# A change to a kernel

A Trainium2 kernel in raw Bass. Each change is traced through the code before it is run; then its result is given, and at the end why.

## The inputs

From the reference program:

~~~python
D_MODEL = 1024
BATCH = 1
SEQ = 256
DEPTH = 2
HEAD_DIM = 64
ROPE_THETA = 10000.0
EPS = 1e-6
Q_BLOCK = 128
A_HEADS = 4
MOBA_BLOCK = 256
MOBA_TOPK = 3
B_HEADS = 8
B_KV_HEADS = 2
WINDOW = 128
C_HEADS = 4
C_HALF = HEAD_DIM // 2
N_BRANCH = 3
D_FF = 2816
CONV_W = 3
A_W = A_HEADS * HEAD_DIM
B_QW = B_HEADS * HEAD_DIM
B_KVW = B_KV_HEADS * HEAD_DIM
C_W = C_HEADS * HEAD_DIM
IN_SIZES = (A_W, A_W, A_W, B_QW, B_KVW, B_KVW, C_W, C_W, C_W, N_BRANCH * D_MODEL)
IN_COLS = sum(IN_SIZES)
SPLIT_POINTS = tuple(np.cumsum(IN_SIZES)[:-1].tolist())
DEPTH_2 = 4
N_MIXERS = 3
RET_HEADS = 4
RET_DK = D_MODEL // RET_HEADS
RET_DV = 2 * RET_DK
RET_CHUNK = 128
GN_EPS = 1e-5
LRU_WIDTH = (5 * D_MODEL) // 4
LRU_BLOCKS = 10
LRU_BLOCK_DIM = LRU_WIDTH // LRU_BLOCKS
CONV_WIDTH = 4
LRU_C = 8.0
MLA_HEADS = 8
MLA_NOPE = 128
MLA_ROPE = 64
MLA_V = 128
MLA_Q_RANK = 384
MLA_KV_RANK = 256
ATTN_BLOCK = 128
D_FF_2 = 4 * D_MODEL
ROPE_BASE = 10000.0
LN_EPS = 1e-5
RMS_EPS = 1e-6
def setup_inputs(seed=0):
    out = dict(first_inputs(seed))
    for name, value in second_inputs(seed + 1).items():
        if name != "x":
            out[name + "_2"] = value
    return out
def setup_inputs(seed=0):
    import zlib
    import numpy as np
    out = dict(_drawn_inputs(seed))
    spreads = {}
    factors = {'qn_a': 8.0,
     'kn_a': 8.0,
     'qn_b': 8.0,
     'kn_b': 8.0,
     'sinks': 7.847,
     'qn_c': 4.759,
     'kn_c': 4.295,
     'subln': 4.365,
     'mlp_norm': 3.463,
     'conv_b': 5.791,
     'ret_gn_g_2': 8.0,
     'lru_conv_b_2': 8.0,
     'lru_b_a_2': 8.0,
     'lru_b_x_2': 8.0,
     'mla_q_norm_2': 8.0,
     'mla_kv_norm_2': 8.0,
     'mla_w_uq_2': 3.663}
    for name, (base, spread) in spreads.items():
        noise = np.random.default_rng([zlib.crc32(name.encode()), seed]).standard_normal(out[name].shape)
        drawn = base * np.exp(spread * noise) if base else spread * noise
        out[name] = __import__('jax').numpy.asarray(drawn.astype(out[name].dtype))
    for name, factor in factors.items():
        out[name] = (out[name] * factor).astype(out[name].dtype)
    return out
~~~

## The kernel

This version passes the check below. Parts that the changes do not touch are left out, as marked.

~~~python
from contextlib import ExitStack
import numpy as np
import concourse.bass as bass
from concourse import mybir
ALU = mybir.AluOpType
ACT = mybir.ActivationFunctionType
F32 = mybir.dt.float32
F32R = mybir.dt.float32r
I32 = mybir.dt.int32
AX = mybir.AxisListType.X
P = 128
S = 256
TT = S // P
D = 1024
DT = D // P
DEPTH = 2
ROWS_DMAS = 5 * DEPTH
HD = 64
EPS = 1e-6
LN_EPS = 1e-5
ALPHA = (2.0 * 4) ** 0.25
A_H, B_H, B_KV, C_H = 4, 8, 2, 4
# ... lines 23 to 34 stand in the diff
NSLOT, SLOT = 5, 2048
AHEAD = 3
NBANK = 4
# ... lines 38 to 49 left out
PF = 192
G_RET, G_LCW, G_LCB, G_BA, G_BX, G_LAM, G_QN, G_KN = 0, 32, 72, 82, 92, 102, 112, 115
G_ALL = 117
NORMS = 8
TAIL, HALVES = 3, 2
T_QA, T_KA, T_QB, T_KB, T_QC, T_KC, T_SUB = 0, 64, 128, 192, 256, 288, 320
T_SINK, T_L = 384, 392
T_ALL = 520
def shape_constants():
# ... lines 59 to 66 left out
    for dim, cc, ss in ((HD, C_CC64, C_SS64), (32, C_CC32, C_SS32)):
# ... lines 68 to 70 left out
        for t in range(TT):
            rows = slice(t * P, (t + 1) * P)
# ... lines 73 to 109 left out
def plan():
    slots, banks, tabs, his = Ring(NSLOT), Ring(NBANK), Ring(1), Ring(1)
    def rows(name, tt):
        for h in range(HALVES):
            banks.take(name, (tt, h))
            his.take(name, (tt, h))
    def bank(name, ns, hi=False):
        for n in ns:
            banks.take(name, n)
            if hi:
                his.take(name, n)
# ... lines 121 to 135 stand in the diff
                bank(f"g{L}", [n])
        gate([0, 1])
# ... lines 138 to 168 left out
        slot(f"w_p{L}", [3])
        bank(f"m{L}", range(8, 12))
# ... lines 171 to 181 stand in the diff
            slot(f"up{L}", [(n, 0), (n, 1)])
            bank(f"up{L}", [(n, 0)])
# ... lines 184 to 186 left out
            if n < 9:
                slot(f"down{L}", [n])
# ... lines 189 to 199 stand in the diff
            slot(f"w1_{n}", [s])
            bank(f"w1_{n}", [s])
# ... lines 202 to 205 left out
        for s in range(1, 16):
            his.take(f"hid{n}", s)
# ... lines 208 to 224 stand in the diff
            bank(k + "o", [2 * h, 2 * h + 1])
            for c in (16 + 2 * h, 17 + 2 * h):
# ... lines 227 to 230 left out
    def layer_norm(n):
        tabs.take("ln", n, weight=32)
    retention(0)
# ... lines 234 to 247 stand in the diff
    tabs.take("lg", 0, weight=32)
    bank("lg", range(10))
# ... lines 250 to 294 left out
def build(nc, I, out):
    slots, banks, tabs, his = plan()
    with ExitStack() as ctx:
# ... lines 298 to 302 left out
        wlo = [sb(f"slot_lo_{r}", SLOT, dt=F32R) for r in range(NSLOT)]
        whi = [sb(f"slot_hi_{r}", SLOT, dt=F32R) for r in range(NSLOT)]
        raw = [nc.alloc_sbuf_tensor_at(f"slot{r}", [P, SLOT], F32, offset=base + r * SLOT * 4) for r in range(NSLOT)]
# ... lines 306 to 310 left out
        par = sb("par", DEPTH, PF)
# ... lines 312 to 319 left out
        bank = [ctx.enter_context(nc.psum_tensor(f"bank{r}", [P, 512], F32)) for r in range(NBANK)]
        acc = ctx.enter_context(nc.psum_tensor("acc", [P, TT, D], F32))
        def area(at, *shape):
            n = int(np.prod(shape))
            a = arena[:, at:at + n]
            if len(shape) == 2:
                return a.rearrange("p (a b) -> p a b", b=shape[1])
            if len(shape) == 3:
                return a.rearrange("p (a b c) -> p a b c", b=shape[1], c=shape[2])
            return a
# ... lines 330 to 343 left out
        tmab = [area(13312 + i * 1280, TT, 640) for i in range(2)]
        sqb = area(11264, TT, 640)
        y1 = xn
# ... lines 347 to 353 stand in the diff
        rq = area(0, 8, S)
        rk = area(2048, 8, S)
        ro = area(0, TT, 2048)
        rtm = area(4096, 4, 512)
        rv = area(6144, TT, 2048)
# ... lines 359 to 376 left out
        def parts(i, at, j, jat, *shape):
# ... lines 378 to 381 left out
        hT = parts(0, 0, 0, 2048, DT, S)
# ... lines 383 to 396 left out
        bank_read = [sem(f"bank_read{r}") for r in range(NBANK)]
# ... lines 398 to 403 left out
        V = {n: sem(n) for n in names}
        block = ctx.enter_context(nc.Block())
        def full(eng, u):
            eng.wait_ge(bank_full[u.r], u.uses + 1)
# ... lines 408 to 414 left out
            def ahead(self, u):
                self.upto(u.seq + AHEAD)
        def evacuated(eng, u):
            eng.wait_ge(bank_read[u.r], u.uses + 2)
        @block.sync
        def _(sp):
            def load(u, *moves):
                sp.wait_ge(slot_free[u.r], u.uses + 1)
                for dst, src in moves:
                    sp.dma_start(dst, src).then_inc(slot_full[u.r], 16)
            def columns(w, c, n=256, k=8):
                def at(r):
# ... lines 427 to 439 stand in the diff
            sp.dma_start(ident, I["consts"][:, C_ID:C_ID + P]).then_inc(V["ident_loaded"], 16)
            gain(0, "attn_norm", 0)
# ... lines 442 to 450 stand in the diff
                        if L:
                            sp.wait_ge(V["xn_ready"], 8)
# ... lines 453 to 461 left out
                put(slots[f"w_p{L}", 1], rows(of("w_pb"), 0))
                put(slots[f"w_p{L}", 2], rows(of("w_pb"), 256))
# ... lines 464 to 473 stand in the diff
                    gain(0, "attn_norm", 1)
                for s in range(9, 12):
                    put(slots[f"down{L}", s], rows(of("w_down"), (s - 1) * 256))
            for at, n, src in ((G_RET, 32, I["ret_gn_g_2"].rearrange("n (f p) -> (n f) p", p=P)),
# ... lines 478 to 484 left out
                sp.dma_start(grow[at:at + n, :], src).then_inc(V["grows_loaded"], 16)
            def layer_norm(n):
                u = tabs["ln", n]
                sp.wait_ge(V["tab_free"], u.uses + 1)
                for k, w in enumerate(("ln_g_2", "ln_b_2")):
                    sp.dma_start(tab[:, k * D:(k + 1) * D],
                                 I[w][n // 2, n % 2, :].rearrange("(o d) -> o d", o=1).to_broadcast([P, D]))\
# ... lines 492 to 509 stand in the diff
                for c in range(16, 24):
                    put(slots[k + "w", c], columns(w, c * 256))
                for c in range(8):
                    if c == 4:
                        layer_norm(6 if n else 0)
# ... lines 515 to 521 stand in the diff
                    for o, w in ((lwa, "lru_w_a_2"), (lwx, "lru_w_x_2")):
                        sp.dma_start(o, I[w][0].rearrange("n d e -> d n e")).then_inc(V["tab_full"], 16)
# ... lines 524 to 531 left out
            def part(u, per, at, w, c, n):
# ... lines 533 to 540 left out
            for i in range(4):
                u, w = slots["muq", i], I["mla_w_uq_2"][0]
                c0, c1 = (2 * i) * (NOPE + ROPE), (2 * i + 1) * (NOPE + ROPE)
# ... lines 544 to 559 left out
        def _(pe):
            done = []
            def mm(o, w, m, start=True, stop=True, inc=None, transpose=False):
                if transpose:
                    i = nc.tensor.transpose(o, w, ident)
                else:
                    i = nc.tensor.matmul(o, w, m, start=start, stop=stop)
                if inc is not None:
                    i.then_inc(inc, 1)
                elif done:
                    i.then_inc(done.pop(0), 1)
            def product(o, ws, ms, start, stop, inc=None):
                for i, (a, b) in enumerate(((0, 0), (0, 1), (1, 0))):
                    mm(o, ws(a), ms(b), start and i == 0, stop and i == 2, inc if i == 2 else None)
            def freed(u):
                done.append(slot_free[u.r])
# ... lines 576 to 581 left out
            def arrived(u):
                pe.wait_ge(slot_lo[u.r], u.uses + 1)
# ... lines 584 to 587 left out
            def open_bank(u):
                pe.wait_ge(bank_read[u.r], u.uses + 1)
                return bank[u.r], bank_full[u.r]
# ... lines 591 to 597 left out
            def token_major(u, b):
                arrived(u)
                o, end = open_bank(b)
# ... lines 601 to 606 stand in the diff
                    pe.wait_ge(ready, count + HALVES * tt + h + 1)
                    o, end = open_bank(banks[name, (tt, h)])
                    for j in range(4):
# ... lines 610 to 616 stand in the diff
                        turned(1)
                    for i, (u, b) in enumerate(pairs):
                        if tt == 0:
                            arrived(u)
                            opened[i] = open_bank(b)
                        o, end = opened[i]
                        token_rows(u, o, tt, end if tt else None,
# ... lines 624 to 635 stand in the diff
                    for k in range(DT):
                        product(o[:, j * S:(j + 1) * S], lambda i: w[i][:, k, j * P:(j + 1) * P],
# ... lines 638 to 661 left out
            def tail(us, lhs, ready, turned):
                for tt in range(TT):
                    for i, u in enumerate(us):
                        last = i == TAIL - 1
# ... lines 666 to 672 left out
            def project(name, n, lhs, ready, turned):
                def of(c):
                    return lambda i: lhs[i][:, 2 * c:2 * c + 2, :]
# ... lines 676 to 702 left out
            def softmax_scores(name, ms, pairs):
                for m in ms:
                    o, end = open_bank(banks[name, m])
                    ab = pairs(m)
                    for tt in range(TT):
                        c0, n = tt * P, (tt + 1) * P
# ... lines 709 to 722 left out
            def ln_turned(n):
                return lambda tt: rows_turned(f"ln{n}", x, tt, V["ln_scaled"], 4 * n)
            def x_turned(tt):
                rows_turned("x0", x, tt, V["x_halves"], 0)
            for L in range(DEPTH):
# ... lines 728 to 734 stand in the diff
                    for i in range(DEPTH):
# ... lines 736 to 743 stand in the diff
                def pairs(m):
                    if m < 4:
# ... lines 746 to 756 left out
                def probs(g, js, first):
# ... lines 758 to 761 left out
                    for j in range(len(js)):
                        src = sc1[:, g % 2, j if g < 3 else 2 * j, :]
# ... lines 764 to 807 left out
                for b, (ks, cs) in enumerate((((0, 1), (0,)), ((2, 3, 4, 5), (1, 2)), ((6, 7), (3,)))):
# ... lines 809 to 822 left out
                    for c in cs:
# ... lines 824 to 863 stand in the diff
                    for i, (kt, q0, c0, nq) in enumerate(((0, 0, 0, S), (1, P, S, P))):
# ... lines 865 to 872 stand in the diff
                        o, end = open_bank(banks[k + "o", 2 * h + tt])
                        weighted(o[:, :], rsd[:, h, :], lambda kt: rv[:, kt, h * RDV:(h + 1) * RDV], tt, end)
# ... lines 875 to 878 left out
                    transposes(banks[k + "t", i], ro, 2 * i)
# ... lines 880 to 891 stand in the diff
                o, end = open_bank(banks["lg", f])
                mm(o[:, 0:S], lwa[:, f, :], lu[:, f, :])
                mm(o[:, S:2 * S], lwx[:, f, :], lu[:, f, :], inc=end)
            done.append(V["tab_free"])
            for c in range(6, 10):
                two_tiles(slots["lw", c], banks["lw", c])
# ... lines 898 to 904 stand in the diff
                product(o[:, 0:S], lambda i: w[i][:, k, P:2 * P],
                        lambda i: hT[i][:, k, :], k == 0, k == DT - 1, end if k == DT - 1 else None)
# ... lines 907 to 912 left out
            for i in range(4):
# ... lines 914 to 921 left out
                if i % 2 == 0:
                    turned, turned_end = open_bank(banks["mq", 4 + i // 2])
# ... lines 924 to 982 left out
        SP, SPA, SPE, SPZ, SPZ2, SPQ = 384, 394, 404, 414, 424, 434
        BN, MV, LVAR, LSTD, LR = 444, 480, 488, 490, 492
        C_SSQ, C_VAR, C_STD, C_R = 496, 500, 504, 508
# ... lines 986 to 988 left out
        def sm(g, k, tt=None, j=None):
# ... lines 990 to 1015 left out
        def chunk_parts(c):
            where = {0: [(qk, 0)], 1: [(qk, 256)], 2: [(v1, V1A)], 3: [(qk, 512)], 4: [(qk, 768)],
# ... lines 1018 to 1023 stand in the diff
            def copy(o, i, u, func=ACT.Copy, **kw):
                return A(o, i, func, **kw).then_inc(bank_read[u.r], 1)
            def split(u):
                act.wait_ge(slot_full[u.r], u.fills)
                A(whi[u.r][:, 0:u.cols], raw[u.r][:, 0:u.cols], ACT.Copy).then_inc(slot_hi[u.r], 1)
            weights = Splitter(split)
            for tt in range(TT):
                act.dma_start(x[:, tt, :], I["x"][0, tt * P:(tt + 1) * P, :]).then_inc(V[f"x_loaded{tt}"], 16)
            for i in range(DEPTH):
                taps = I["conv_w"][i].rearrange("j (f p) -> (j f) p", p=P)
                for dst, src in ((prows[0:8, i, 0, :], I["attn_norm"][i].rearrange("(f p) -> f p", p=P)),
# ... lines 1035 to 1038 left out
                    act.dma_start(dst, src).then_inc(V["rows_loaded"], 16)
            act.dma_start(posi[:, :], I["positions_2"].to_broadcast([P, S])).then_inc(V["pos_loaded"], 16)
            for r in range(NBANK):
                act.sem_inc(bank_read[r], 1)
            def roots_next():
                A(col(JUNK), col(LEPS), ACT.Sqrt)
            def hi_rows(name, tt):
                for h in range(HALVES):
                    u = banks[name, (tt, h)]
                    full(act, u)
                    A(hT[0][:, 4 * h:4 * h + 4, tt * P:(tt + 1) * P], bank[u.r][:, :].rearrange("p (a s) -> p a s", s=P),
                      ACT.Copy).then_inc(V["hi_out"], 1)
            def back_copies(name, keys):
# ... lines 1052 to 1058 stand in the diff
                    if n:
                        act.wait_ge(V["x_ready"], 2 * (n - 1) + tt + 1)
                    else:
                        act.wait_ge(V[f"x_loaded{tt}"], 16)
                    A(xn[:, tt, :], x[:, tt, :], ACT.Square, accum_out=col(N_SSQ + tt)).then_inc(V["x_squared"], 1)
                    act.wait_ge(V["var_ready"], 2 * n + tt + 1)
                    A(col(N_STD + tt), col(N_VAR + tt), ACT.Sqrt).then_inc(V["std_ready"], 1)
# ... lines 1066 to 1068 left out
            def exps(maxed, probs, g, count, scale, sc, sink=False):
# ... lines 1070 to 1072 left out
                for tt in range(TT):
                    c0, c1 = tt * P, (2 * tt + 1) * P
# ... lines 1075 to 1085 left out
            for L in range(DEPTH):
# ... lines 1087 to 1089 left out
                def squares(k, o, c, n, h0, nh, chunks):
                    for chunk in chunks:
                        evacuated(act, banks[f"qkv{L}", chunk])
# ... lines 1093 to 1112 stand in the diff
                    full(act, u)
                    copy(gat[:, 2 * n:2 * n + 2, :], bank[u.r][:, :].rearrange("p (a s) -> p a s", s=S), u,
                         func=ACT.Sigmoid)
                def turned(js, g):
                    for i, j in enumerate(js):
                        u = banks[f"pt{L}", j]
                        full(act, u)
                        copy(pt1[:, g % 2, i, :], bank[u.r][:, 0:MAP], u)
# ... lines 1121 to 1129 left out
                for g, (js, gs) in enumerate((((0, 1, 2, 3), (4, 5)), ((4, 5, 6, 7), (6,)), ((8, 9, 10, 11), (7,)),
# ... lines 1131 to 1133 left out
                    if g == 0:
                        act.wait_ge(V["lam_in"], L + 1)
                        A(col(LAM_E, 2), col(LAM, 2), ACT.Exp).then_inc(V["lam_exp"], 1)
# ... lines 1137 to 1182 left out
            def copies(name, k, dst, func=ACT.Copy):
                u = banks[name, k]
                full(act, u)
                copy(dst, bank[u.r][:, :].rearrange("p (a s) -> p a s", s=dst.shape[-1]), u, func=func)
            def layer_norm(n, last=False):
                roots_next()
                for tt in range(TT):
# ... lines 1190 to 1192 left out
                    A(col(LSTD + tt), col(LSSQ + tt), ACT.Sqrt, scale=1.0 / D, bias=col(LEPS)).then_inc(V["ln_std"], 1)
                    if not last:
                        hi_rows(f"ln{n}", tt)
            def mlp(n):
                w1, w2 = f"w1_{n}", f"w2_{n}"
                def step(s, n):
# ... lines 1199 to 1207 left out
                    A(hid[0][:, s % 3, :, :], hq[:, s % 3, :, :], ACT.Copy).then_inc(V["hi_out"], 1)
# ... lines 1209 to 1212 left out
            def project(name, n):
                for c in range(n - 1):
# ... lines 1215 to 1231 stand in the diff
                    A(col(LSTD, 2), col(LVAR, 2), ACT.Sqrt).then_inc(V["gn_std"], 1)
                    copies(k + "w", 16 + 2 * h, rg[:, 4 * h:4 * h + 2, :], ACT.Silu)
                    weights.ahead(slots[k + "w", 17 + 2 * h])
                    copies(k + "w", 17 + 2 * h, rg[:, 4 * h + 2:4 * h + 4, :], ACT.Silu)
                for i in range(8):
                    evacuated(act, banks[k + "t", i])
                    A(ryT[0][:, 2 * i:2 * i + 2, :], rg[:, 2 * i:2 * i + 2, :], ACT.Copy).then_inc(V["hi_out"], 1)
                project(k + "wo", 8)
            act.wait_ge(V["angles_ready"], 1)
            A(trig[:, :, :], trig[:, :, :], ACT.Sin).then_inc(V["trig_ready"], 1)
# ... lines 1242 to 1246 left out
            weights.ahead(slots["r0wo", 7])
            mlp(0)
# ... lines 1249 to 1256 stand in the diff
                    f = 2 * c + j
                    i = A(lu[:, f, :], bank[u.r][:, j * S:(j + 1) * S], ACT.Identity,
                          scale=parg[:, G_LCW + 30 + f:G_LCW + 31 + f], bias=parg[:, G_LCB + f:G_LCB + f + 1])
                i.then_inc(V["conv_scaled"], 1)
# ... lines 1261 to 1268 left out
            for g in range(2):
# ... lines 1270 to 1274 left out
                A(lr[:, fs, :], la[:, fs, :], ACT.Square).then_inc(V["lru_exp"], 1)
                weights.ahead(slots["lw", 7 + g])
            for g in range(2):
                fs = slice(5 * g, 5 * g + 5)
                act.wait_ge(V["lru_ratio"], g + 1)
                A(lth[:, fs, :], lth[:, fs, :], ACT.Sqrt).then_inc(V["lru_root"], 1)
# ... lines 1281 to 1283 left out
            for g in range(2):
                fs = slice(5 * g, 5 * g + 5)
                act.wait_ge(V["lru_product"], g + 1)
                A(lyT[0][:, fs, :], lr[:, fs, :], ACT.Copy).then_inc(V["hi_out"], 1)
# ... lines 1288 to 1302 left out
            for i, (c0, n) in enumerate(((0, QR), (QR, KVR))):
                for tt in range(TT):
                    last = A(mcsq[:, tt, c0:c0 + n], mc[:, tt, c0:c0 + n], ACT.Square, accum_out=col(C_SSQ + 2 * i + tt))
# ... lines 1306 to 1339 left out
        def _(dve):
            T, TS, TTO = nc.vector.tensor_copy, nc.vector.tensor_scalar, nc.vector.tensor_tensor
            STT, RED = nc.vector.scalar_tensor_tensor, nc.vector.tensor_reduce
# ... lines 1343 to 1424 left out
            def angles(s):
                rows, even, odd = trig[:, :, :], trig[:, 0:4:2, :], trig[:, 1:4:2, :]
# ... lines 1427 to 1451 left out
                if s == 9:
                    d()
                    TS(rows, ang, 3.1415925, -3.1415925, ALU.min, ALU.max).then_inc(V["angles_ready"], 1)
            d()
            for L in range(DEPTH):
# ... lines 1457 to 1469 left out
                    nc.vector.reciprocal(per_head(K_R, h0, nh), per_head(K_STD, h0, nh))
                    d()
# ... lines 1472 to 1478 stand in the diff
                            params_out()
                            dve.wait_ge(V["loaded"], 16)
# ... lines 1481 to 1543 left out
                def values(g, js):
                    u, nh = banks[f"y{L}", g], len(js)
                    full(dve, u)
                    c = (0, 256, 512, 768, 896)[g]
                    for tt in range(TT):
                        r = sm(g, 4, tt)
                        if g >= 3:
                            r = r.rearrange("p (h c) -> p h c", c=2)[:, :, 0]
                        last = TTO(y1[:, tt, c:c + nh * HD].rearrange("p (h n) -> p h n", n=HD),
                                   bank[u.r][:, tt * nh * HD:(tt + 1) * nh * HD].rearrange("p (h n) -> p h n", n=HD),
                                   spread(r, nh, HD), ALU.mult)
                    last.then_inc(bank_read[u.r], 1)
# ... lines 1556 to 1661 left out
            def copies(name, k, dst):
                u = banks[name, k]
                full(dve, u)
                T(dst, bank[u.r][:, :].rearrange("p (a s) -> p a s", s=dst.shape[-1])).then_inc(bank_read[u.r], 1)
# ... lines 1666 to 1741 left out
                def of(a, rows=slice(0, P)):
                    return a[rows, 0:w].rearrange("p (a s) -> p a s", s=S)
# ... lines 1744 to 1752 left out
            def retention(n):
# ... lines 1754 to 1776 left out
                for h in range(RH):
                    weights.ahead(slots[k + "w", 16 + 2 * h])
                    us = [banks[k + "o", 2 * h + tt] for tt in range(TT)]
# ... lines 1780 to 1791 left out
                    for tt, u in enumerate(us):
                        TS(ro[:, tt, h * RDV:(h + 1) * RDV], bank[u.r][:, :], col(MV + 2 * tt), col(LR + tt),
                           ALU.subtract, ALU.mult).then_inc(bank_read[u.r], 1)
# ... lines 1795 to 1801 left out
                for i in range(8):
                    u = banks[k + "t", i]
                    full(dve, u)
                    for j in range(2):
                        f = 2 * i + j
                        last = STT(out=rg[:, f, :], in0=bank[u.r][:, j * S:(j + 1) * S],
                                   scalar=parg[:, G_RET + 16 * n + f:G_RET + 16 * n + f + 1], in1=rg[:, f, :],
                                   op0=ALU.mult, op1=ALU.mult)
                    last.then_inc(bank_read[u.r], 1)
# ... lines 1811 to 1824 left out
            weights.ahead(slots["r0wo", 7])
# ... lines 1826 to 1835 stand in the diff
                        tap = G_LCW + 10 * (3 - sh) + f
                        last = STT(out=lu[:, f, sh:S], in0=bank[u.r][:, j * S:(j + 1) * S - sh],
# ... lines 1838 to 1840 left out
                last.then_inc(bank_read[u.r], 1)
# ... lines 1842 to 1956 left out
        def _(pool):
            TTO, T, TS = nc.gpsimd.tensor_tensor, nc.gpsimd.tensor_copy, nc.gpsimd.tensor_scalar
# ... lines 1959 to 2011 left out
~~~

## The check

Each version is built for the chip and then run in the instruction-level simulator with its race detector on. The run must end, and the outputs must be finite and agree with the reference within bounds. A version can fail by a data race, a semaphore race, a deadlock, NaN or inf, wrong values, a read of memory that it has not written, or a refusal by the build. The simulator fills memory that was never written with NaN and refuses most reads of bytes that still belong to an earlier tile. The race detector takes semaphore waits and drains, with what follows from them, as order. Queue order serves between TensorE's matmuls and transposes, except in the row-tile case below; on another engine it does not order a compute instruction's write after an earlier compute instruction's read, whatever the distance. It also counts as data races, when nothing orders them, two engines on one PSUM bank and 32-partition quadrant, reads included; two matmuls from different row tiles of one tiling mode into one bank and quadrant; and two Pool instructions in which different Q7 cores both read or both write the same 16 partitions, the cores being counted from each operand's start partition. A wait on an engine's compute instruction covers its earlier compute instructions. Most reads of SBUF or PSUM bytes last written under another tensor's name are refused, padding included.

## Change 1, to the kernel above

~~~diff
--- before.py
+++ after.py
@@ -23,12 +23,13 @@
 QKV = 2304
 ROPED = 1664
 QA, KA, VA, QB, KB, VB, QC, KC, VC = 0, 256, 512, 768, 1280, 1408, 1536, 1792, 2048
-CHUNKS = (6, 7, 0, 1, 3, 5, 4, 2, 8)
+PAIRS = ((6, 7), (0, 1), (3, 4), (5,), (2, 8))
 QA1, QB1, QC1, V1A, V1B, V1C = 0, 512, 1152, 0, 256, 384
 FF = 2816
 FFT = FF // P
 RH, RDK, RDV = 4, 256, 512
 LW = 1280
+LRU_ORDER = (2, 0, 1, 3, 4)
 LT = LW // P
 MH, NOPE, ROPE, MV, QR, KVR = 8, 128, 64, 128, 384, 256
 FF2 = 4096
@@ -121,15 +122,19 @@
     def slot(name, ns, cols=SLOT, dmas=1):
         for n in ns:
             slots.take(name, n, weight=16 * dmas).cols = cols
+    def head(name, weights, ns, out, keys, dmas=1):
+        rows(name, 0)
+        slot(weights, ns, dmas=dmas)
+        bank(out, [keys[0]])
+        rows(name, 1)
+        bank(out, [keys[1]])
     for L in range(DEPTH):
-        rows(f"n1{L}", 0)
-        for i, c in enumerate(CHUNKS):
-            slot(f"w_in{L}", [c])
-            bank(f"qkv{L}", [c])
-            if i == 1:
-                rows(f"n1{L}", 1)
-                if L == 0:
-                    bank("par", [0])
+        head(f"n1{L}", f"w_in{L}", PAIRS[0], f"qkv{L}", [(6, tt) for tt in range(TT)])
+        if L == 0:
+            bank("par", [0])
+        for c in PAIRS[1:]:
+            slot(f"w_in{L}", c)
+            bank(f"qkv{L}", [(c[0], tt) for tt in range(len(c))])
         def gate(ns):
             for n in ns:
                 slot(f"w_in{L}", [9 + n])
@@ -171,11 +176,7 @@
         for f in range(4):
             his.take(f"merged{L}", f)
         slot(f"w_out{L}", range(4))
-        rows(f"n2{L}", 0)
-        for gv in range(2):
-            slot(f"up{L}", [(0, gv)])
-            bank(f"uph{L}", [gv])
-        rows(f"n2{L}", 1)
+        head(f"n2{L}", f"up{L}", [(0, i) for i in range(2)], f"uph{L}", range(TT), 2)
         bank(f"up{L}", [(0, 0)])
         his.take(f"hidb{L}", 0)
         for n in range(1, 11):
@@ -189,11 +190,7 @@
             his.take(f"hidb{L}", n)
         slot(f"down{L}", range(9, 12))
     def mlp(n):
-        rows(f"ln{2 * n}", 0)
-        for s in range(2):
-            slot(f"w1_{n}", [s])
-            bank(f"w1h_{n}", [s])
-        rows(f"ln{2 * n}", 1)
+        head(f"ln{2 * n}", f"w1_{n}", range(2), f"w1h_{n}", range(TT))
         bank(f"w1_{n}", [0])
         his.take(f"hid{n}", 0)
         for s in range(2, 16):
@@ -208,17 +205,15 @@
         slot(f"w2_{n}", range(14, 17))
     def retention(n):
         k = f"r{n}"
-        name = f"ln5" if n else "x0"
-        rows(name, 0)
-        for c in (8, 9):
+        head("ln5" if n else "x0", k + "w", (8, 9), k + "w", [(8, tt) for tt in range(TT)])
+        if n == 0:
+            bank("par", [1])
+        for c in range(8):
             slot(k + "w", [c])
             bank(k + "w", [c])
-        rows(name, 1)
-        if n == 0:
-            bank("par", [1])
-        for c in (*range(8), *range(10, 16)):
-            slot(k + "w", [c])
-            bank(k + "w", [c])
+        for c in (10, 12, 14):
+            slot(k + "w", [c, c + 1])
+            bank(k + "w", [(c, tt) for tt in range(TT)])
         tabs.take(k + "decay", 0, weight=16)
         bank(k + "s", range(4))
         for h in range(4):
@@ -234,14 +229,9 @@
     layer_norm(0)
     mlp(0)
     layer_norm(1)
-    rows("ln1", 0)
-    for c in range(2):
-        slot("lw", [c])
-        bank("lwh", [c])
-    rows("ln1", 1)
-    bank("lw", [0])
+    head("ln1", "lw", range(2), "lwh", range(TT))
     slot("lw", [2])
-    bank("lw", [2, 1])
+    bank("lw", [2, 0, 1])
     for c in (3, 4, 5):
         slot("lw", [c])
         bank("lw", [c])
@@ -347,7 +337,7 @@
         tmc = [xn[:, :, i * 512:(i + 1) * 512] for i in range(2)]
         ang = area(8192, 4, S)
         lnsq = area(10240, D)
-        back = area(10240, 2, TT, S)
+        back = area(10240, TT, 512)
         cgv = area(0, 4, 2, S)
         sgl = area(2048, 4, S)
         hq = area(4096, 3, 2, S)
@@ -427,13 +417,18 @@
                     return (raw[r][:, 0:k * n].rearrange("p (k n) -> p k n", n=n),
                             w[:, c:c + n].rearrange("(k p) n -> p k n", p=P))
                 return at
+            def half(w, c, i, n=512, to=0):
+                def at(r):
+                    return (raw[r][:, :].rearrange("p (k n) -> p k n", n=512)[:, :, to:to + n],
+                            w[i * 512:(i + 1) * 512, c:c + n].rearrange("(k p) n -> p k n", p=P))
+                return at
             def rows(w, c):
                 def at(r):
                     return (raw[r][:, :].rearrange("p (k n) -> p k n", n=D),
                             w[c:c + 2 * P, :].rearrange("(k p) n -> p k n", p=P))
                 return at
-            def put(u, what):
-                load(u, what(u.r))
+            def put(u, *what):
+                load(u, *(w(u.r) for w in what))
             def gain(half, name, L):
                 sp.dma_start(tab[:, half * D:(half + 1) * D], I[name][L:L + 1].to_broadcast([P, D]))\
                     .then_inc(V["gain_loaded"], 16)
@@ -442,9 +437,13 @@
             for L in range(DEPTH):
                 def of(name):
                     return I[name][L]
-                for i, c in enumerate((*CHUNKS, *range(9, 21))):
-                    u = slots[f"w_in{L}", c]
-                    put(u, columns(of("w_in"), c * 256))
+                parts = [(c[i], [half(of("w_in"), c[0] * 256, i)] if c[1] == c[0] + 1 else
+                          [half(of("w_in"), c[j] * 256, i, 256, j * 256) for j in range(2)])
+                         for c in PAIRS if len(c) == 2 for i in range(2)]
+                parts.insert(6, (5, [columns(of("w_in"), 5 * 256)]))
+                parts += [(c, [columns(of("w_in"), c * 256)]) for c in range(9, 21)]
+                for i, (c, what) in enumerate(parts):
+                    put(slots[f"w_in{L}", c], *what)
                     if i == 1 and L == 0:
                         sp.dma_start(con[:, P:C_ALL], I["consts"][:, P:C_ALL]).then_inc(V["loaded"], 16)
                     if i == 12:
@@ -464,10 +463,12 @@
                 put(slots[f"w_p{L}", 3], rows(of("w_pc"), 0))
                 for c in range(4):
                     put(slots[f"w_out{L}", c], rows(of("w_out"), c * 256))
-                for s in range(11):
+                for i in range(2):
+                    put(slots[f"up{L}", (0, i)], half(of("w_up"), 0, i, 256), half(of("w_up"), FF, i, 256, 256))
+                for s in range(1, 11):
                     put(slots[f"up{L}", (s, 0)], columns(of("w_up"), s * 256))
                     put(slots[f"up{L}", (s, 1)], columns(of("w_up"), FF + s * 256))
-                    if 0 < s < 9:
+                    if s < 9:
                         put(slots[f"down{L}", s], rows(of("w_down"), (s - 1) * 256))
                 if L == 0:
                     sp.wait_ge(V["xn_ready"], 4)
@@ -492,18 +493,25 @@
                         .then_inc(V["tab_full"], 16)
             def mlp(n):
                 w1, w2 = I["mlp_w1_2"][n], I["mlp_w2_2"][n]
-                put(slots[f"w1_{n}", 0], columns(w1, 0))
-                for s in range(1, 16):
+                for i in range(2):
+                    put(slots[f"w1_{n}", i], half(w1, 0, i))
+                for s in range(2, 16):
                     put(slots[f"w1_{n}", s], columns(w1, s * 256))
-                    if 1 < s < 15:
+                    if s < 15:
                         put(slots[f"w2_{n}", s - 1], rows(w2, (s - 2) * 256))
                 layer_norm(2 * n + 1)
                 for s in range(14, 17):
                     put(slots[f"w2_{n}", s], rows(w2, (s - 1) * 256))
             def retention(n):
                 k, w, wo = f"r{n}", I["ret_w_in_2"][n], I["ret_w_o_2"][n]
-                for c in (8, 9, *range(8), *range(10, 16)):
+                def values(c):
+                    for i in range(2):
+                        put(slots[k + "w", c + i], half(w, c * 256, i))
+                values(8)
+                for c in range(8):
                     put(slots[k + "w", c], columns(w, c * 256))
+                for c in (10, 12, 14):
+                    values(c)
                 u = tabs[k + "decay", 0]
                 sp.wait_ge(V["tab_free"], u.uses + 1)
                 sp.dma_start(tab[:, 0:RH * MAP], I["decay"]).then_inc(V["tab_full"], 16)
@@ -515,7 +523,9 @@
                     put(slots[k + "wo", c], rows(wo, c * 256))
             retention(0)
             mlp(0)
-            for c in range(5):
+            for i in range(2):
+                put(slots["lw", i], half(I["lru_w_in_2"][0], LW, i))
+            for c in range(2, 5):
                 put(slots["lw", c], columns(I["lru_w_in_2"][0], LW + c * 256))
                 if c == 2:
                     sp.wait_ge(V["tab_free"], tabs["lg", 0].uses + 1)
@@ -601,6 +611,18 @@
                 for tt in range(TT):
                     token_rows(u, o, tt, end if tt == TT - 1 else None)
                 freed(u)
+            def half_rows(u, o, tt, i, end=None):
+                w = [part[u.r][:, :].rearrange("p (k n) -> p k n", n=512) for part in (whi, wlo)]
+                for k in range(4):
+                    product(o[:, :], lambda a: hT[a][:, 4 * i + k, tt * P:(tt + 1) * P], lambda a: w[a][:, k, :],
+                            (i, k) == (0, 0), (i, k) == (1, 3), end if (i, k) == (1, 3) else None)
+            def token_pair(us, bs):
+                opened = [open_bank(b) for b in bs]
+                for i, u in enumerate(us):
+                    arrived(u)
+                    for tt in range(TT):
+                        half_rows(u, opened[tt][0], tt, i, opened[tt][1])
+                    freed(u)
             def rows_turned(name, src, tt, ready, count):
                 flush()
                 for h in range(HALVES):
@@ -610,7 +632,19 @@
                         f = 4 * h + j
                         mm(o[:, j * P:(j + 1) * P], src[:, tt, f * P:(f + 1) * P], None, inc=end if j == 3 else None,
                            transpose=True)
-            def head(name, turned, pairs, held=()):
+            def head(name, turned, us, bs):
+                for tt in range(TT):
+                    if tt:
+                        turned(1)
+                    o, end = open_bank(bs[tt])
+                    for i, u in enumerate(us):
+                        if tt == 0:
+                            arrived(u)
+                        evacuated(pe, banks[name, (tt, i)])
+                        half_rows(u, o, tt, i, end)
+                        if tt:
+                            freed(u)
+            def head_by_chunks(name, turned, pairs, held=()):
                 opened = {}
                 for tt in range(TT):
                     if tt:
@@ -624,12 +658,12 @@
                                    [banks[name, (tt, h)] for h in range(HALVES)] if i == 0 else ())
                         if tt and u not in held:
                             freed(u)
-            def turned_back(i, src, b):
-                evacuated(pe, src)
+            def turned_back(name, i, b):
                 o, end = open_bank(b)
-                for j in range(2):
-                    for tt in range(TT):
-                        mm(o[:, j * S + tt * P:j * S + (tt + 1) * P], back[:, i, tt, j * P:(j + 1) * P], None,
+                for tt in range(TT):
+                    evacuated(pe, banks[name, tt])
+                    for j in range(2):
+                        mm(o[:, j * S + tt * P:j * S + (tt + 1) * P], back[:, tt, i * S + j * P:i * S + (j + 1) * P], None,
                            inc=end if (j, tt) == (1, 1) else None, transpose=True)
             def feature_major(o, end, w, h):
                 for j in range(2):
@@ -728,7 +762,8 @@
                 turned = rms_turned(f"n1{L}", 2 * L)
                 if L == 0:
                     turned(0)
-                head(f"n1{L}", turned, [(slots[f"w_in{L}", c], banks[f"qkv{L}", c]) for c in CHUNKS[0:2]])
+                head(f"n1{L}", turned, [slots[f"w_in{L}", c] for c in PAIRS[0]],
+                     [banks[f"qkv{L}", (6, tt)] for tt in range(TT)])
                 if L == 0:
                     wait(V["rows_loaded"], ROWS_DMAS * 16)
                     o, end = open_bank(banks["par", 0])
@@ -736,8 +771,11 @@
                         nc.tensor.transpose(o[:, i * PF:i * PF + 64], prows[0:64, i, 0, :], ident[0:64, 0:64])
                         mm_t = nc.tensor.transpose(o[:, i * PF + 64:(i + 1) * PF], prows[:, i, 1, :], ident)
                     mm_t.then_inc(end, 1)
-                for c in CHUNKS[2:]:
-                    token_major(slots[f"w_in{L}", c], banks[f"qkv{L}", c])
+                for c in PAIRS[1:]:
+                    if len(c) == 1:
+                        token_major(slots[f"w_in{L}", c[0]], banks[f"qkv{L}", (c[0], 0)])
+                    else:
+                        token_pair([slots[f"w_in{L}", n] for n in c], [banks[f"qkv{L}", (c[0], tt)] for tt in range(TT)])
                 def gates(ns):
                     for n in ns:
                         two_tiles(slots[f"w_in{L}", 9 + n], banks[f"g{L}", n])
@@ -824,40 +862,41 @@
                         freed(slots[f"w_p{L}", c])
                 turned = rms_turned(f"n2{L}", 2 * L + 1)
                 project(f"w_out{L}", 4, mrgs, lambda c: pe.wait_ge(V["merged"], L * 4 + (c + 1)), turned)
-                head(f"n2{L}", turned, [(slots[f"up{L}", (0, gv)], banks[f"uph{L}", gv]) for gv in range(2)])
+                head(f"n2{L}", turned, [slots[f"up{L}", (0, i)] for i in range(2)], [banks[f"uph{L}", tt] for tt in range(TT)])
                 open_acc()
-                turned_back(0, banks[f"uph{L}", 0], banks[f"up{L}", (0, 0)])
+                turned_back(f"uph{L}", 0, banks[f"up{L}", (0, 0)])
                 for s in range(1, 11):
                     two_tiles(slots[f"up{L}", (s, 0)], banks[f"up{L}", (s, 0)])
                     if s == 1:
-                        turned_back(1, banks[f"uph{L}", 1], banks[f"up{L}", (0, 1)])
+                        turned_back(f"uph{L}", 1, banks[f"up{L}", (0, 1)])
                     two_tiles(slots[f"up{L}", (s, 1)], banks[f"up{L}", (s, 1)])
                     if s < 9:
                         down(f"down{L}", s, L * 11)
                 down_tail(f"down{L}", 11, L * 11, x_turned if L else rms_turned("n11", 2))
             def mlp(n, turned):
-                head(f"ln{2 * n}", ln_turned(2 * n), [(slots[f"w1_{n}", s], banks[f"w1h_{n}", s]) for s in range(2)])
+                head(f"ln{2 * n}", ln_turned(2 * n), [slots[f"w1_{n}", i] for i in range(2)],
+                     [banks[f"w1h_{n}", tt] for tt in range(TT)])
                 open_acc()
-                turned_back(0, banks[f"w1h_{n}", 0], banks[f"w1_{n}", 0])
+                turned_back(f"w1h_{n}", 0, banks[f"w1_{n}", 0])
                 for s in range(2, 16):
                     two_tiles(slots[f"w1_{n}", s], banks[f"w1_{n}", s])
                     if s == 2:
-                        turned_back(1, banks[f"w1h_{n}", 1], banks[f"w1_{n}", 1])
+                        turned_back(f"w1h_{n}", 1, banks[f"w1_{n}", 1])
                     if s < 15:
                         down(f"w2_{n}", s - 1, 22 + 16 * n)
                 down_tail(f"w2_{n}", 16, 22 + 16 * n, turned)
             def retention(n):
                 k = f"r{n}"
-                head("ln5" if n else "x0", ln_turned(5) if n else x_turned,
-                     [(slots[k + "w", c], banks[k + "w", c]) for c in (8, 9)])
+                head("ln5" if n else "x0", ln_turned(5) if n else x_turned, [slots[k + "w", c] for c in (8, 9)],
+                     [banks[k + "w", (8, tt)] for tt in range(TT)])
                 if n == 0:
                     wait(V["grows_loaded"], 8 * 16)
                     o, end = open_bank(banks["par", 1])
                     nc.tensor.transpose(o[:, 0:G_ALL], grow[0:G_ALL, :], ident[0:G_ALL, 0:G_ALL]).then_inc(end, 1)
                 for c in range(8):
                     two_tiles(slots[k + "w", c], banks[k + "w", c])
-                for c in range(10, 16):
-                    token_major(slots[k + "w", c], banks[k + "w", c])
+                for c in (10, 12, 14):
+                    token_pair([slots[k + "w", c + i] for i in range(2)], [banks[k + "w", (c, tt)] for tt in range(TT)])
                 wait(V["rot_out"], (8, 19)[n])
                 for h in range(RH):
                     o, end = open_bank(banks[k + "s", h])
@@ -865,8 +904,9 @@
                         for e in range(2):
                             mm(o[:, c0:c0 + nq], rk[:, 2 * h + e, kt * P:(kt + 1) * P],
                                rq[:, 2 * h + e, q0:q0 + nq], e == 0, e == 1, end if (i, e) == (1, 1) else None)
-                for c in range(8, 16):
-                    evacuated(pe, banks[k + "w", c])
+                for c in range(8, 16, 2):
+                    for tt in range(TT):
+                        evacuated(pe, banks[k + "w", (c, tt)])
                 for h in range(RH):
                     in_sbuf(k + "s", [h])
                     for tt in range(TT):
@@ -880,12 +920,12 @@
                 project(k + "wo", 8, ryT, lambda c: pe.wait_ge(V["ry_ready"], 8 * n + c + 1), ln_turned(6 if n else 0))
             retention(0)
             mlp(0, ln_turned(1))
-            head("ln1", ln_turned(1), [(slots["lw", c], banks["lwh", c]) for c in range(2)])
-            turned_back(0, banks["lwh", 0], banks["lw", 0])
+            head("ln1", ln_turned(1), [slots["lw", c] for c in range(2)], [banks["lwh", tt] for tt in range(TT)])
             for c in range(2, 6):
                 two_tiles(slots["lw", c], banks["lw", c])
                 if c == 2:
-                    turned_back(1, banks["lwh", 1], banks["lw", 1])
+                    for i in range(2):
+                        turned_back("lwh", i, banks["lw", i])
             pe.wait_ge(V["tab_full"], tabs["lg", 0].fills)
             for f in range(LT):
                 in_sbuf("lw", [f // 2])
@@ -898,7 +938,7 @@
             project("lwo", 5, lyT, lambda c: pe.wait_ge(V["lru_y"], 1 if c < 2 else 2), ln_turned(2))
             mlp(1, ln_turned(3))
             u = slots["mw", 2]
-            head("ln3", ln_turned(3), [(slots["mw", c], banks["mw", c]) for c in (2, 0)], held=(u,))
+            head_by_chunks("ln3", ln_turned(3), [(slots["mw", c], banks["mw", c]) for c in (2, 0)], held=(u,))
             o, end = open_bank(banks["mk", 0])
             w = wide(u.r)
             for k in range(DT):
@@ -1018,6 +1058,10 @@
                      5: [(qk, 1024), (v1, V1B)], 6: [(qk, QC1)], 7: [(qk, QC1 + 256)], 8: [(v1, V1C)]}[c]
             n = 256 // len(where)
             return [(i * n, n, o, at) for i, (o, at) in enumerate(where)]
+        def pair_parts(c):
+            (_, n, o, at), = chunk_parts(c[0])
+            (_, m, o2, at2), = chunk_parts(c[1])
+            return [(0, n + m, o, at)] if o is o2 and at2 == at + n else [(0, n, o, at), (n, m, o2, at2)]
         @block.scalar
         def _(act):
             A = nc.scalar.activation
@@ -1052,7 +1096,7 @@
                 for i, k in enumerate(keys):
                     u = banks[name, k]
                     full(act, u)
-                    copy(back[:, i, :, :], bank[u.r][:, :].rearrange("p (t n) -> p t n", t=TT), u)
+                    copy(back[:, i, :], bank[u.r][:, :], u)
             def rms_norm(name, n):
                 roots_next()
                 for tt in range(TT):
@@ -1093,20 +1137,29 @@
                     A(o, qk[:, :, c:c + n], ACT.Square).then_inc(V["qk_squared"], 1)
                     act.wait_ge(V["qk_var"], L * 3 + (k + 1))
                     A(per_head(K_STD, h0, nh), per_head(K_VAR, h0, nh), ACT.Sqrt).then_inc(V["qk_std"], 1)
-                for i, c in enumerate(CHUNKS):
-                    weights.ahead(slots[f"w_in{L}", c])
-                    if i == 2:
-                        squares(0, tmc[0][:, :, :], QC1, 512, 18, 16, (6, 7))
-                    if i == 4:
-                        squares(1, tmab[0][:, :, 0:512], QA1, 512, 0, 8, (0, 1))
-                    if i == 7:
-                        squares(2, sqb, QB1, 640, 8, 10, (3, 5, 4))
-                    u = banks[f"qkv{L}", c]
-                    full(act, u)
-                    for c0, n, o, at in chunk_parts(c):
-                        last = A(o[:, :, at:at + n], bank[u.r][:, :].rearrange("p (t n) -> p t n", t=TT)[:, :, c0:c0 + n],
-                                 ACT.Copy)
-                    last.then_inc(bank_read[u.r], 1)
+                for c in PAIRS:
+                    for i in c:
+                        weights.ahead(slots[f"w_in{L}", i])
+                        if i == 0:
+                            squares(0, tmc[0][:, :, :], QC1, 512, 18, 16, ((6, 0), (6, 1)))
+                        if i == 3:
+                            squares(1, tmab[0][:, :, 0:512], QA1, 512, 0, 8, ((0, 0), (0, 1)))
+                        if i == 2:
+                            squares(2, sqb, QB1, 640, 8, 10, ((3, 0), (3, 1), (5, 0)))
+                    if len(c) == 1:
+                        u = banks[f"qkv{L}", (c[0], 0)]
+                        full(act, u)
+                        for c0, n, o, at in chunk_parts(c[0]):
+                            last = A(o[:, :, at:at + n], bank[u.r][:, :].rearrange("p (t n) -> p t n", t=TT)[:, :, c0:c0 + n],
+                                     ACT.Copy)
+                        last.then_inc(bank_read[u.r], 1)
+                    else:
+                        for tt in range(TT):
+                            u = banks[f"qkv{L}", (c[0], tt)]
+                            full(act, u)
+                            for c0, n, o, at in pair_parts(c):
+                                last = A(o[:, tt, at:at + n], bank[u.r][:, c0:c0 + n], ACT.Copy)
+                            last.then_inc(bank_read[u.r], 1)
                 def gate(n):
                     weights.ahead(slots[f"w_in{L}", 9 + n])
                     u = banks[f"g{L}", n]
@@ -1215,17 +1268,21 @@
                     weights.ahead(slots[name, c])
             def retention(n):
                 k = f"r{n}"
+                def values(c):
+                    for tt in range(TT):
+                        copies(k + "w", (c, tt), rv[:, tt:tt + 1, (c - 8) * 256:(c - 6) * 256])
                 for c in (8, 9):
                     weights.ahead(slots[k + "w", c])
-                    copies(k + "w", c, rv[:, :, (c - 8) * 256:(c - 7) * 256])
+                values(8)
                 for c in range(8):
                     weights.ahead(slots[k + "w", c])
-                for c in range(10, 16):
-                    weights.ahead(slots[k + "w", c])
+                for c in (10, 12, 14):
+                    for i in range(2):
+                        weights.ahead(slots[k + "w", c + i])
                     if n == 0 and c == 10:
                         act.wait_ge(V["softplus_in"], 1)
                         A(col(SPE, LT), col(SPA, LT), ACT.Exp, scale=-1.0).then_inc(V["softplus_exp"], 1)
-                    copies(k + "w", c, rv[:, :, (c - 8) * 256:(c - 7) * 256])
+                    values(c)
                 for h in range(RH):
                     weights.ahead(slots[k + "w", 16 + 2 * h])
                     act.wait_ge(V["gn_var"], 4 * n + h + 1)
@@ -1249,8 +1306,8 @@
             layer_norm(1)
             weights.ahead(slots["w2_0", 16])
             back_copies("lwh", range(2))
-            for c in range(5):
-                weights.ahead(slots["lw", c])
+            for i, c in enumerate(LRU_ORDER):
+                weights.ahead(slots["lw", i])
                 u = banks["lw", c]
                 full(act, u)
                 for j in range(2):
@@ -1472,7 +1529,7 @@
                 def gates_ahead(*ns):
                     for n in ns:
                         weights.ahead(slots[f"w_in{L}", 9 + n])
-                for i, c in enumerate(CHUNKS):
+                for i, c in enumerate(c for pair in PAIRS for c in pair):
                     weights.ahead(slots[f"w_in{L}", c])
                     if i == 2:
                         if L == 0:
@@ -1826,10 +1883,10 @@
             mlp(0)
             layer_norm(1)
             weights.ahead(slots["w2_0", 16])
-            for c in range(5):
-                weights.ahead(slots["lw", c])
+            for i, c in enumerate(LRU_ORDER):
+                weights.ahead(slots["lw", i])
                 u = banks["lw", c]
-                dve.wait_ge(V["conv_scaled"], 44 + c + 1)
+                dve.wait_ge(V["conv_scaled"], 44 + i + 1)
                 for sh in (1, 2, 3):
                     for j in range(2):
                         f = 2 * c + j
~~~

### Trace

1. The diff, hunk by hunk.
 - Constants: `CHUNKS` becomes `PAIRS`; `LRU_ORDER` is new.
 - `plan()`: a `head` helper takes rows of tile 0, two slots, bank 0, rows of tile 1, bank 1. It serves `n1`, `n2` (`dmas=2`), `ln{2n}`, `x0`/`ln5` and `ln1`. Bank keys become `(c, tt)`. The lru banks become `[2, 0, 1]`.
 - `back` becomes `area(10240, TT, 512)`.
 - sync: `half` loads 512 rows by n columns; `put` takes several moves; the load order follows.
 - PE: `half_rows`, `token_pair`, a new `head`, `head_by_chunks`, and `turned_back` by name; the callers follow.
 - ACT: `pair_parts`, `back_copies`, the qkv copies, retention `values`, the lru order.
 - DVE: the qkv `weights.ahead` loop and the lru order.

2. `half`: `raw[r]` is [P, 2048], viewed as (k=4, n=512). The source is `w[i*512:(i+1)*512, c:c+n]`, 4 row tiles by n columns. With n=512 it fills 2048 columns. With n=256 and `to` 0 or 256 it fills half of each 512-wide row. Both sides are p, k, n with 4 and n equal, so the shapes agree.

3. Slot weights. `load` adds 16 per move, and the slot weight is `16 * dmas`. For `w_in` the pair (6,7) is adjacent, so one move. (0,1) and (3,4) are adjacent too. (2,8) is not adjacent: `[half(c[j]*256, i, 256, j*256) for j in range(2)]` makes two moves, +32. What does the plan take? `slot(f"w_in{L}", c)` for c in `PAIRS[1:]` has the default `dmas=1`, hence weight 16 for slots 2 and 8. By contrast `up` passes `2` to `head` and so to `slot(..., dmas=2)`, matching its two moves.

4. Does that mismatch matter? ACT's split does `act.wait_ge(slot_full[u.r], u.fills)`. The body of `Ring.take` is left out, but `weight=16 * dmas` is the sum that `fills` counts, as `tabs.take("ln", n, weight=32)` with two 16-increment DMAs confirms. For slot `w_in0,2` at previous fill total F on its ring register, `fills` is F+16 while the two DMAs bring F+32. The wait at F+16 may pass with one DMA whole, or with parts of both. The Trainium skill's DMA page says that only the full increment means that all data has landed, and that two DMAs in flight on one semaphore can fill a lower count early. So ACT's `A(whi[u.r][:, 0:u.cols], raw[u.r]...)` may read columns that the second DMA is still writing.

5. Does another line force 32? `slot_free` on `load` orders the earlier readers before the DMA, not the DMA before the split. The split waits are `slot_full` only. DVE's low-part split is in omitted lines, but ACT's read stands alone in the printed code. No printed wait covers the second move.

6. Is the order of chunk loads consistent with the plan? Plan slots: 6,7,0,1,3,4,5,2,8. Loads: pairs of length 2 give 6,7,0,1,3,4,2,8; `parts.insert(6, (5, ...))` puts 5 after 3,4. The orders match. `i == 12` still counts nine entries, then 9 onward, as before.

7. Later uses of the same ring register: 5 slots, so the register of `w_in0,2` is reused five loads later with `fills` F+32, already met by the earlier DMAs' 32. That next split would therefore need no new DMA at all: `wait_ge(F+32)` passes once the old load has landed. Is it otherwise stopped? `weights.ahead` runs the splitter AHEAD slots on; ACT can reach that split before the new load. The shift never heals, as the count stays 16 ahead; a second layer adds another 16. Stale or racing reads of `raw` follow for every later use of both registers.

8. PE `head`: for tt=0, both u are awaited; `evacuated(pe, banks[name, (tt, i)])` makes rows f = 4i..4i+3 present before `half_rows` with `4*i+k`, which fits `rows_turned` where half h holds 4h+j. `half_rows` starts at (0,0) and stops at (1,3): start and end are right. The bank o is 512 fp32, one bank.

9. Bank order in `head`: rows (0,0),(0,1), key 0, rows (1,0),(1,1), key 1: six takes over four banks. `turned(1)` precedes `open_bank(bs[1])`, matching the plan. Inside `token_pair` two banks open in order (c,0),(c,1), with groups in separate banks, so `first_mm` does not clear across them.

10. `back`: 2×512 floats = 1024, the same as 2·2·256. Each `back[:, tt, :]` holds 512 columns; `turned_back` reads `i*S + j*P`, chunk i of the 512, and waits on both tt. For `uph` the first 256 are the gate half, the next 256 the value half, consistent with `to=256`.

11. `pair_parts`: (6,7): QC1, +256, one target. (0,1): 0, 256, joined. (3,4): 512 and 768, joined. (2,8): V1A=0, V1C=384 in `v1`, not adjacent, two copies. Chunk 5 stays at 1024 and V1B. `squares` indexes: after (6,7) at i==0, after (0,1) at i==3, after (3,4),(5) at i==2: correct.

12. Retention `values(c)`: `rv[:, tt:tt+1, (c-8)*256:(c-6)*256]`, so c=8 gives 0:512, c=14 gives 1536:2048. `copies` rearranges with s=512, a=1: good. Lru: plan `[2, 0, 1]`, PE does two_tiles 2 and then turns 0, 1, and ACT and DVE use order 2,0,1,3,4; `44 + i + 1` counts by position. Consistent.

13. DVE's `for i, c in enumerate(c for pair in PAIRS for c in pair)` keeps nine trips in plan order. Its i thresholds, tied to left-out lines, may wait on banks under old keys, but that cannot be told here.

14. Weighing. Every other hunk balances. The (2,8) pair sends 32 to a slot counted as 16. What is met first is the split of slot 2 in layer 0: the count of 16 can be met by either move's DMA, or by a mixture of both. This reads as a data race on `raw`, or as a semaphore race since different increments can meet the wait at F+16. The two moves are issued back to back on one semaphore with nothing between them, so a wait at a midpoint can be met by different subsets of increments. The semaphore check concerns exactly such a wait, and it is met at the wait itself, before the split reads a byte. The forecast is a semaphore race, with a data race on the slot as the near alternative.

Verdict before the run: it fails with a semaphore race (chance of passing: 4 in 100).

### Result

The version failed with a semaphore race.

~~~text
SemaphoreRace: Activation (I-15531) waits for semaphore $102 slot_full2 >= 32, which can be met by SP (I-87) (incremented it to 32) and also by SP (I-88) (incremented it to 48): on hardware the wait may pass after either.
~~~

## Trying a fix

Steps 3 and 4 found it: `slot_full2` holds 16 from chunk 0, so chunk 2's planned total is 32, while its two moves, I-87 and I-88, bring 32 and 48. Chunk 8 has the same slip on register 3; the plan must count both moves.

~~~diff
--- before.py
+++ after.py
@@ -134,5 +134,5 @@
             bank("par", [0])
         for c in PAIRS[1:]:
-            slot(f"w_in{L}", c)
+            slot(f"w_in{L}", c, dmas=1 if c[-1] - c[0] < len(c) else 2)
             bank(f"qkv{L}", [(c[0], tt) for tt in range(len(c))])
         def gate(ns):
~~~

Only (2, 8) now takes weight 32 per slot; (0, 1), (3, 4) and (5,) keep 16. Chunk 2's split then waits for 48, after both moves, and later totals follow. The two `up` moves already had `dmas=2`. No space or order changes. The remaining risk is a second fault that the early stop hid, perhaps against left-out Vector lines. Chance of passing: 82 in 100.

The patched version passed the check.

The run confirms that booking both moves of the (2, 8) slots is enough for the check; the patched version was not run on a chip. The patch cures the fault: the split now waits for both DMAs, and nothing of the change is given up. Passing a weight beside each pair in `PAIRS` would do as well. "chunk 2's" is loose: slot 2 holds 512 rows of both chunks. No run tested the other hunks alone.

## Why change 1 failed

An increment that a wait does not count races when it can meet the wait in place of one that the wait counted and is ordered neither after the wait nor after the increments that the wait counted. The wait for 32 does not count the second move, and `load` issues the two moves with no wait between them or after them. The split reads what both bring, so the count booked for the slot has to include both. Before the change, `put(u, columns(of("w_in"), c * 256))` issued one DMA per `w_in` slot, which matched the default `dmas=1`.

A chip would be harmed too: by the Trainium skill's DMA page, two DMAs in flight on one semaphore can fill an early count before the data has landed, so the split could copy stale columns (not run).

The trace in hindsight. Steps 3 and 4 decided it, and the F of step 4 is 16.

Step 7's "a second layer adds another 16" is unsupported for the same registers: layer 1's placement depends on partly omitted `plan()` lines. Step 4's reading of `fills` rested on the unprinted `Ring`; the message bears it out. Step 13 was left open on omitted lines, and the patched version, which changes only the weight, clears it for the simulator. Step 14's near alternative, a data race on the slot, would have the same cause, and the patched version shows none.

To carry over. When a change lets one slot be filled by several DMAs, compare for every slot the number of moves issued with the weight the plan books, above all where one branch issues one move and another issues two.
